# A change to a kernel

A Trainium2 kernel in Tile. Each change is traced through the code before it is run; then its result is given, and at the end why.

## The inputs

From the reference program:

~~~python
D_MODEL = 1024
BATCH = 1
SEQ = 256
DEPTH = 1
N_MIXERS = 3
CONF_CONV_WIDTH = 31
POOL_WINDOWS = (2, 4, 8, 16)
POOL_GROUPS = len(POOL_WINDOWS)
POOL_GROUP_DIM = D_MODEL // POOL_GROUPS
SHORT_CONV_WIDTH = 3
FFN_CONV_WIDTH = 3
D_FF = 2816
RMS_EPS = 1e-6
LN_EPS = 1e-5
N_A = (DEPTH + N_MIXERS - 1) // N_MIXERS
N_B = (DEPTH + N_MIXERS - 2) // N_MIXERS
N_C = (DEPTH + N_MIXERS - 3) // N_MIXERS
DEPTH_2 = 2
CHUNK = 64
N_MEM = 256
HEAD_DIM = 64
MIX_WIDTH = (D_MODEL * 3) // 4
N_MIX_HEADS = MIX_WIDTH // HEAD_DIM
MEM_WIDTH = D_MODEL - MIX_WIDTH
N_MEM_HEADS = MEM_WIDTH // HEAD_DIM
DECAY_LORA = 64
AAA_LORA = 64
GATE_LORA = 128
Q_BLOCK = 128
N_MIXERS_2 = 2
N_RWKV = (DEPTH_2 + 1) // 2
N_SB = DEPTH_2 // 2
ALPHA = (2 * DEPTH_2) ** 0.25
BETA = (8 * DEPTH_2) ** -0.25
LNX_EPS = 64e-5
RWKV_SHIFT = 3 * MIX_WIDTH + DECAY_LORA + AAA_LORA + GATE_LORA
RWKV_IN = RWKV_SHIFT + MEM_WIDTH
SB_IN = 3 * MIX_WIDTH + MEM_WIDTH
_drawn_inputs = setup_inputs
def setup_inputs(seed=0):
    out = dict(first_inputs(seed))
    for name, value in second_inputs(seed + 1).items():
        if name != "x":
            out[name + "_2"] = value
    return out
def setup_inputs(seed=0):
    import zlib
    import numpy as np
    out = dict(_drawn_inputs(seed))
    spreads = {}
    factors = {'norm_pre_mix': 3.3,
     'norm_post_mix': 3.123,
     'norm_post_ffn': 3.879,
     'a_pw1_b': 7.69,
     'a_dw_b': 4.049,
     'a_ln_g': 2.985,
     'a_ln_b': 8.0,
     'a_pw2_b': 5.195,
     'f_dw_b': 6.976,
     'rwkv_w_up_2': 8.0,
     'rwkv_k_k_2': 4.919,
     'rwkv_k_a_2': 2.982,
     'rwkv_lnx_g_2': 8.0,
     'rwkv_lnx_b_2': 8.0}
    for name, (base, spread) in spreads.items():
        noise = np.random.default_rng([zlib.crc32(name.encode()), seed]).standard_normal(out[name].shape)
        drawn = base * np.exp(spread * noise) if base else spread * noise
        out[name] = __import__('jax').numpy.asarray(drawn.astype(out[name].dtype))
    for name, factor in factors.items():
        out[name] = (out[name] * factor).astype(out[name].dtype)
    return out
~~~

## The kernel

This version passes the check below. Parts that the changes do not touch are left out, as marked.

~~~python
from contextlib import ExitStack
import numpy as np
import concourse.bass as bass
import concourse.tile as tile
from concourse import mybir
F32 = mybir.dt.float32
F32R = mybir.dt.float32r
AF = mybir.ActivationFunctionType
ALU = mybir.AluOpType
AX = mybir.AxisListType
PSUM = bass.MemoryType.PSUM
P = 128
T = 256
KD = 8
NF = 22
HD = 64
NP = 6
CW = 31
UNIT = 1024
N_PE_CONV = 5
RWKV_ORDER = [18, 19, 20, 21] + [j for g in range(3) for j in (
    6 + 2 * g, 7 + 2 * g, 2 * g, 2 * g + 1)] + list(range(12, 18))
ALPHA = 4.0 ** 0.25
RMS_EPS = 1e-6
LN_EPS = 1e-5
LNX_EPS = 64e-5
EXPM05 = float(np.exp(-0.5))
VECS = [
    ("c", 8), ("mod_b", 48), ("norm_pre_mix", 8), ("norm_post_mix", 8), ("norm_pre_ffn", 8),
    ("norm_post_ffn", 8), ("a_pw1_b", 16), ("a_dw_w", CW * 8), ("a_dw_b", 8), ("a_ln_g", 8),
# ... lines 31 to 40 left out
ALL = ("first", "ffn1", "rwkv", "ffn2", "ffn3", "sb", "ffn4")
# ... lines 42 to 45 left out
CONSTS_SB = [("tri", 128), ("negtri", 128), ("bias", 384)]
# ... lines 47 to 52 left out
NCONST = sum(c for _, c in CONSTS)
def constants():
# ... lines 55 to 72 left out
    c["bias"] = np.concatenate([b, np.zeros((P, P)), b], axis=1)
    c["scanm"] = np.broadcast_to((np.arange(T) % HD != 0)[None, :], (P, T))
    return [np.concatenate([np.asarray(c[n], np.float32).reshape(P, k) for n, k in l], axis=1)
            for l in (CONSTS, CONSTS_SB)]
def lay_out(inp, parts=ALL):
    def fm(a):
        return np.ascontiguousarray(a.T.reshape(KD, P, T).transpose(1, 0, 2).reshape(P, KD * T))
    def out_major(w):
        k, m = w.shape
        return w.reshape(KD, P, m // P, P).transpose(2, 1, 0, 3).reshape(m // P, P, UNIT)
    def k_major(w):
        return w.reshape(-1, P, UNIT)
    def moving(w):
        m = w.shape[1] // 256
        return w.reshape(2, 4, P, m, 256).transpose(3, 0, 2, 1, 4).reshape(2 * m, P, UNIT)
    def tail(w, n=4):
        return w[-n * P:].reshape(n, P, 4, 256).transpose(2, 1, 0, 3).reshape(4, P, UNIT)
    def square(w):
        return np.concatenate([k_major(w)[:4], tail(w)])
    def ffn(g, u, w):
        g, u, dn = out_major(g), out_major(u), k_major(w)
        o = []
        for j in range(NF):
            o += [g[j], u[j]]
            if 0 <= j - 2 < NF - 4:
                o.append(dn[j - 2])
        return np.concatenate([np.stack(o), tail(w)])
    d = {}
    d["x"] = fm(inp["x"][0])
    d["mem"] = fm(inp["mem_2"][0])
    d["vecs"] = np.concatenate(
        [np.ascontiguousarray(inp[n]).reshape(cols, P).T for n, cols in VECS], axis=1)
    d["lora"] = np.concatenate([
        np.concatenate([inp["rwkv_w_up_2"][0], inp["rwkv_a_up_2"][0]], axis=0),
# ... lines 107 to 118 stand in the diff
    kv = inp["w_mem_kv_2"]
    mem = list(out_major(kv[:, :256])) + list(moving(kv[:, 256:]))
    need_mem = "rwkv" in parts or "sb" in parts
    if need_mem:
        seq.append(mem[0])
    for i in range(2):
        for n in (1, 2):
            if f"ffn{2 * i + n}" in parts:
                seq += list(ffn(inp[f"ffn{n}_w_gate_2"][i], inp[f"ffn{n}_w_up_2"][i],
                                inp[f"ffn{n}_w_down_2"][i]))
            if n == 1 and i == 0 and need_mem:
                seq += mem[1:]
            if n == 1 and i == 0 and "rwkv" in parts:
                seq += list(out_major(inp["rwkv_w_in_2"][0])[RWKV_ORDER])
            if n == 1 and i == 1 and "sb" in parts:
# ... lines 134 to 136 left out
                seq += [qk[18], qk[19], qk[0], qk[6]]
                for p in range(3):
                    seq += list(val[2 * p:2 * p + 2])
                    if p < 2:
                        seq += [qk[1 + p], qk[7 + p]]
                seq += [qk[j] for p in range(3, NP) for j in (p, 6 + p)]
            if n == 1 and ("rwkv", "sb")[i] in parts:
                seq += list(square(inp["w_out_2"][i]))
    assert len(seq) % 2 == 0
    d["w"] = np.concatenate(seq, axis=1).reshape(P, -1, 2 * UNIT).transpose(1, 0, 2)
    d["consts"], d["consts_sb"] = constants()
    return {k: np.ascontiguousarray(v) for k, v in d.items()}
class Stream:
    def __init__(self, b, chunks):
        self.b = b
        self.chunks = chunks
        self.n_dma = 0
        self.n_split = 0
        self.n_use = 0
        self.half = []
        self.raw, self.parts = {}, {}
    def load(self, upto):
# ... lines 159 to 165 stand in the diff
        for _ in range(self.n_split, upto):
            assert not self.half
            self.split_hi()
            self.split_lo()
# ... lines 170 to 176 stand in the diff
        hi = b.whi.tile([P, UNIT], F32R, name="whi", tag="whi")
        b.nc.scalar.copy(out=hi, in_=raw)
        self.half.append((raw, hi))
    def split_lo(self):
        if not self.half:
            return
        b = self.b
        raw, hi = self.half.pop(0)
        lo = b.wlo.tile([P, UNIT], F32R, name="wlo", tag="wlo")
        b.nc.vector.tensor_tensor(out=lo, in0=raw, in1=hi.bitcast(F32), op=ALU.subtract)
        self.parts[self.n_split] = (hi, lo)
        self.n_split += 1
        if self.n_split % 2 == 0:
            i = self.n_split // 2 - 1
            self.raw.pop(i)
            self.load(i + 1 + b.RAW)
    def take(self, ahead=True):
        u = self.n_use
# ... lines 195 to 210 stand in the diff
    NT = 4
    WARM = 6
    WARM0 = 12
    def __init__(self, ctx, tc, dr, out, parts):
        self.tc, self.nc, self.dr, self.out = tc, tc.nc, dr, out
        self.parts = parts
        self.npool = 0
        e = ctx.enter_context
        self.const = e(tc.tile_pool(name="const", bufs=1))
        self.wraw = e(tc.tile_pool(name="wraw", bufs=self.RAW))
        self.whi = e(tc.tile_pool(name="whi", bufs=self.LEAD + 2))
        self.wlo = e(tc.tile_pool(name="wlo", bufs=self.LEAD + 2))
        self.act = e(tc.tile_pool(name="act", bufs=1))
        self.ps_gu = e(tc.tile_pool(name="ps_gu", bufs=2, space=PSUM))
        self.xr = self.act.tile([P, KD, T], F32, name="xr")
        self.xh = self.act.tile([P, KD, T], F32R, name="xh")
        self.xl = self.act.tile([P, KD, T], F32R, name="xl")
        self.ys = self.act.tile([P, KD, 2, T], F32, name="ys")
# ... lines 229 to 232 left out
    def vec(self, name, i=0, n=1):
        o = VOFF[name] + i
        return self.vecs[:, o:o + n]
# ... lines 236 to 238 left out
    def pool(self, name, space=None, bufs=1, **kw):
        if space is not None:
            kw["space"] = space
        self.npool += 1
        return self.tc.tile_pool(name=f"{name}{self.npool}", bufs=bufs, reuse_waits="tile", **kw)
# ... lines 244 to 254 left out
    def preload(self, func):
        self.nc.scalar.activation(out=self.dummy, in_=self.one1, func=func)
    def fill_gap(self):
        if self.fillers:
            self.fillers.pop(0)()
        else:
            self.keep_warm(self.WARM0)
    def keep_warm(self, n):
        w = self.stream.parts.get(self.stream.n_use)
# ... lines 264 to 266 left out
        for _ in range(n):
            self.nc.tensor.matmul(ps[:, 0, :], lhsT=w[0][:, 0:P], rhs=w[0][:, 0:T], start=True,
                                  stop=True, skip_group_check=True)
    def pump(self, us):
        while us > 0 and self.bg:
            cost, fn = self.bg.pop(0)
            fn()
            us -= cost
    def mm3(self, out, wh, wl, xh, xl, start, stop):
        mm = self.nc.tensor.matmul
        mm(out, lhsT=wh, rhs=xh, start=start, stop=False, skip_group_check=True)
        mm(out, lhsT=wh, rhs=xl, start=False, stop=False, skip_group_check=True)
        mm(out, lhsT=wl, rhs=xh, start=False, stop=stop, skip_group_check=True)
    def gemm_out(self, ps, xh, xl):
        for _ in self.gemm_out_parts(ps, xh, xl):
            pass
    def gemm_out_parts(self, ps, xh, xl):
        wh, wl = self.stream.take()
        for k in range(KD):
            c = slice(k * P, k * P + P)
            self.mm3(ps, wh[:, c], wl[:, c], xh[:, k, :], xl[:, k, :], k == 0, k == KD - 1)
            if k % 2 and k < KD - 1:
                yield 0.66, 1.1 if k == 1 else 0.0, 0.0
    def gemm_outs(self, banks, xh, xl):
        mm = self.nc.tensor.matmul
        ws = [self.stream.take() for _ in range(2 * len(banks))]
        for k in range(KD):
            c = slice(k * P, k * P + P)
            for q in range(3):
                for i, (wh, wl) in enumerate(ws):
                    mm(banks[i // 2][:, i % 2, :], lhsT=(wh, wl, wh)[q][:, c],
                       rhs=(xh, xh, xl)[q][:, k, :], start=k == 0 and q == 0 and i % 2 == 0,
                       stop=k == KD - 1 and q == 2, skip_group_check=True)
    def gemm_tok(self, ps, xh, xl, u):
        mm = self.nc.tensor.matmul
        wh, wl = self.stream.take()
        for m in range(4):
            k = 4 * u + m
            c = slice(m * T, m * T + T)
            for i in range(2):
                t = slice(i * P, i * P + P)
                mm(ps[:, i, :], lhsT=xh[:, k, t], rhs=wh[:, c], start=k == 0 and i == 0, stop=False,
                   skip_group_check=True)
                mm(ps[:, i, :], lhsT=xh[:, k, t], rhs=wl[:, c], start=False, stop=False,
                   skip_group_check=True)
                mm(ps[:, i, :], lhsT=xl[:, k, t], rhs=wh[:, c], start=False, stop=k == KD - 1,
                   skip_group_check=True)
    def gemm_acc(self, acc, ah, al, first):
        wh, wl = self.stream.take()
        for o in range(KD):
            c = slice(o * P, o * P + P)
            self.mm3(acc[o // 2][:, o % 2, :], wh[:, c], wl[:, c], ah, al, first and o % 2 == 0, False)
    def gemm_tail(self, acc, his, los, st, on_tiles):
        def tile(w, b, o, i):
            c = slice((2 * i + o) * P, (2 * i + o) * P + P)
            self.mm3(acc[b][:, o, :], w[0][:, c], w[1][:, c], his[i], los[i], False,
                     i == self.NT - 1)
        for b in range(2):
            w = self.stream.take(False)
            for _ in range(1 + b):
                self.stream.split_hi()
# ... lines 328 to 333 left out
            self.stream.split_lo()
        ws = [self.stream.take(False) for _ in range(2)]
        self.stream.split_hi()
        for k in (4, 6, 5, 7):
# ... lines 338 to 342 left out
            if k == 4:
                self.stream.split_lo()
# ... lines 345 to 350 left out
        self.stream.split_lo()
    def gemm_square(self, st, on_tiles):
        acc = [self.acc_tile(i) for i in range(4)]
        n = KD - self.NT
        for k in range(n):
            self.gemm_acc(acc, self.xh[:, k, :], self.xl[:, k, :], k == 0)
        self.gemm_tail(acc, [self.xh[:, k, :] for k in range(n, KD)],
                       [self.xl[:, k, :] for k in range(n, KD)], st, on_tiles)
    def split_act(self, hi, lo, src):
        self.nc.scalar.copy(out=hi, in_=src)
        self.nc.vector.tensor_tensor(out=lo, in0=src, in1=hi.bitcast(F32), op=ALU.subtract)
    def setup(self):
        nc = self.nc
        c = self.const
        self.vecs = c.tile([P, NV], F32, name="vecs")
        nc.sync.dma_start(out=self.xr.rearrange("p k t -> p (k t)"), in_=self.dr["x"])
        nc.scalar.dma_start(out=self.vecs, in_=self.dr["vecs"])
        if "first" in self.parts:
            self.cact = self.act.tile([P, UNIT], F32, name="cact")
            nc.scalar.dma_start(out=self.cact, in_=self.dr["c"].to_broadcast([P, UNIT]))
        self.inv = c.tile([P, 1], F32, name="inv")
        nc.vector.memset(self.inv, 1.0 / 1024)
# ... lines 373 to 378 stand in the diff
            nc.vector.memset(self.epst[e], e)
        if self.need_mem:
            self.memk = c.tile([P, 2, T], F32, name="memk")
            self.memv = c.tile([P, 2, T], F32, name="memv")
        self.cst = c.tile([P, NCONST], F32, name="cst")
        nc.scalar.dma_start(out=self.cst, in_=self.dr["consts"])
    def apply_tiles(self):
        return ((0, 1), (1, 2), (2, 4), (4, 6), (6, 8))
    def ln_out(self, bc, g, b):
        nc = self.nc
        groups = self.apply_tiles()
        def norm(i, q):
            if i < len(groups):
                k0, k1 = groups[i]
                y = self.ys[:, k0:k1, 0, :]
                nc.vector.tensor_tensor(out=y, in0=y, in1=bc[:, q:q + 1, :].to_broadcast([P, k1 - k0, T]),
                                        op=ALU.add if q else ALU.mult)
        norm(0, 0)
        for i, (k0, k1) in enumerate(groups):
            norm(i, 1)
            for k in range(k0, k1):
                if not self.last:
                    nc.scalar.activation(out=self.xh[:, k, :], in_=self.ys[:, k, 0, :],
                                         func=AF.Identity, scale=g[:, k:k + 1], bias=b[:, k:k + 1])
                nc.vector.tensor_scalar(out=self.xr[:, k, :], in0=self.ys[:, k, 0, :],
# ... lines 404 to 409 left out
            else:
                nc.vector.tensor_tensor(out=self.xl[:, k0:k1, :], in0=self.xr[:, k0:k1, :],
                                        in1=self.xh[:, k0:k1, :].bitcast(F32), op=ALU.subtract)
    def rms_scale(self, bc, src, pairs=None):
        nc = self.nc
        for k0, k1 in pairs or self.apply_tiles():
            nc.vector.tensor_tensor(out=self.ys[:, k0:k1, 0, :], in0=src[:, k0:k1, :],
                                    in1=bc[:, 0:1, :].to_broadcast([P, k1 - k0, T]), op=ALU.mult)
            yield k0, k1
    def modulate(self, k0, k1, g, sh):
        for k in range(k0, k1):
            y = self.ys[:, k, 0, :]
            self.nc.vector.tensor_scalar(out=y, in0=y, scalar1=g[:, k:k + 1], scalar2=sh[:, k:k + 1],
                                         op0=ALU.mult, op1=ALU.add)
        self.split_act(self.xh[:, k0:k1, :], self.xl[:, k0:k1, :], self.ys[:, k0:k1, 0, :])
    def mod_mult(self, raw):
        r = raw.rearrange("p (a k) -> p a k", a=2)
        self.nc.vector.tensor_tensor(out=r, in0=r, in1=self.cact.unsqueeze(1).to_broadcast([P, 2, UNIT]),
                                     op=ALU.mult)
    def mod_sum(self, raw, tiles):
        for h, j in enumerate(tiles):
            r = raw[:, h * UNIT:(h + 1) * UNIT]
            self.nc.scalar.activation(out=r, in_=r, func=AF.Copy, accum_out=self.mod[:, j:j + 1])
# ... lines 433 to 448 stand in the diff
        if not self.need_mem:
            return
        nc = self.nc
        self.memp = ExitStack()
        mp = self.memp.enter_context(self.pool("memp", side="right"))
        self.mh = mp.tile([P, KD, T], F32R, name="mh")
        self.ml = mp.tile([P, KD, T], F32R, name="ml")
        with self.pool("mem") as lp:
            m = lp.tile([P, KD, T], F32, name="m")
            nc.sync.dma_start(out=m.rearrange("p k t -> p (k t)"), in_=self.dr["mem"])
# ... lines 459 to 481 left out
    def ffn(self, conv, st, on_tiles):
        self.mark("ffn")
        with self.pool("ffn") as self.fp:
            first = [self.acc_tile(2), self.acc_tile(3)]
            self.gemm_outs(first, self.xh, self.xl)
            hs = [self.ffn_gate(gu, j, conv) for j, gu in enumerate(first)]
            acc = None
            for j in range(2, NF):
                gu = self.gu_tile()
                for o in range(2):
                    self.gemm_out(gu[:, o, :], self.xh, self.xl)
                if acc is None:
                    acc = [self.acc_tile(i) for i in range(4)]
                if j - 2 < NF - self.NT:
                    self.gemm_acc(acc, *hs.pop(0), j == 2)
                hs.append(self.ffn_gate(gu, j, conv))
                self.pump(2.0)
            self.preload(AF.Sqrt)
            self.mark("ffn tail")
            self.gemm_tail(acc, [h[0] for h in hs], [h[1] for h in hs], st, on_tiles)
    def ffn_gate(self, gu, j, conv):
        nc = self.nc
        h = self.fp.tile([P, T], F32, name="h", tag="h", bufs=2)
        hh = self.fp.tile([P, T], F32R, name="hh", tag="hh", bufs=self.NT + 1)
        hl = self.fp.tile([P, T], F32R, name="hl", tag="hl", bufs=self.NT + 1)
        sg = self.fp.tile([P, T], F32, name="sg", tag="sg", bufs=2)
        if conv:
            u = self.fp.tile([P, 2, T], F32, name="u", tag="u", bufs=2)
            for s in range(2):
                f = j + s * NF
                nc.scalar.activation(out=u[:, s, :], in_=gu[:, s, :], func=AF.Identity,
                                     scale=self.vec("f_dw_w", 2 * 2 * NF + f),
                                     bias=self.vec("f_dw_b", f))
                for tap, sh in ((1, 1), (0, 2)):
                    nc.vector.scalar_tensor_tensor(
                        out=u[:, s, sh:], in0=gu[:, s, :T - sh],
                        scalar=self.vec("f_dw_w", tap * 2 * NF + f), in1=u[:, s, sh:], op0=ALU.mult,
                        op1=ALU.add)
            nc.scalar.activation(out=sg, in_=u[:, 0, :], func=AF.Silu)
            nc.vector.tensor_tensor(out=h, in0=u[:, 1, :], in1=sg, op=ALU.mult)
        else:
            nc.scalar.activation(out=sg, in_=gu[:, 0, :], func=AF.Silu)
            nc.vector.tensor_tensor(out=h, in0=gu[:, 1, :], in1=sg, op=ALU.mult)
        self.split_act(hh, hl, h)
        return hh, hl
# ... lines 527 to 602 stand in the diff
        ul = cp.tile([P, max(npe, 1), CW - 1 + T], F32R, name="ul")
        nc.vector.memset(uh[:, :, :CW - 1].bitcast(F32), 0.0)
        nc.vector.memset(ul[:, :, :CW - 1].bitcast(F32), 0.0)
        def conv_dve(j, i):
            y = self.ys[:, j, 0, :]
            def first():
                nc.vector.tensor_scalar(out=y, in0=upad[:, i, 0:T], scalar1=self.vec("a_dw_w", j),
                                        scalar2=self.vec("a_dw_b", j), op0=ALU.mult, op1=ALU.add)
            def tap(t):
                nc.vector.scalar_tensor_tensor(out=y, in0=upad[:, i, t:t + T],
                                               scalar=self.vec("a_dw_w", t * 8 + j), in1=y,
                                               op0=ALU.mult, op1=ALU.add)
            self.bg.append((0.2, first))
            for t in range(1, CW):
                self.bg.append((0.33, lambda t=t: tap(t)))
            self.bg.append((0.0, lambda: st.add(j, j + 1)))
        for j in order:
            gu = banks[j]
            sg = cp.tile([P, T], F32, name="sg", bufs=2)
            nc.scalar.activation(out=sg, in_=gu[:, 1, :], func=AF.Sigmoid,
                                 bias=self.vec("a_pw1_b", 8 + j))
            if j < ndv:
                u = upad[:, j, CW - 1:]
            else:
                u = cp.tile([P, T], F32, name="uf", bufs=2)
            nc.vector.scalar_tensor_tensor(out=u, in0=gu[:, 0, :], scalar=self.vec("a_pw1_b", j),
                                           in1=sg, op0=ALU.add, op1=ALU.mult)
            if j < ndv:
                conv_dve(j, j)
            else:
                self.split_act(uh[:, j - ndv, CW - 1:], ul[:, j - ndv, CW - 1:], u)
        self.mod_later(8, 20)
        self.mark("conv")
# ... lines 636 to 649 stand in the diff
        while len(self.bg) > 12:
            self.pump(0.1)
        self.preload(AF.Sqrt)
        bc = st.finish(LN_EPS, AF.Silu)
        for k0, k1 in self.apply_tiles():
            n = k1 - k0
            y = self.ys[:, k0:k1, 0, :]
            for q, op in ((0, ALU.mult), (1, ALU.add)):
                nc.vector.tensor_tensor(out=y, in0=y, in1=bc[:, q:q + 1, :].to_broadcast([P, n, T]),
                                        op=op)
            for k in range(k0, k1):
                nc.scalar.activation(out=self.ys[:, k, 0, :], in_=self.ys[:, k, 0, :], func=AF.Silu,
                                     scale=self.vec("a_ln_g", k), bias=self.vec("a_ln_b", k))
            self.split_act(self.xh[:, k0:k1, :], self.xl[:, k0:k1, :], y)
        self.mark("pw2")
        st = Norm(self, False)
        def on_tiles(k0, k1, ps):
            for k in range(k0, k1):
                nc.scalar.activation(out=self.ys[:, k, 0, :], in_=ps[:, k - k0, :], func=AF.Identity,
                                     bias=self.vec("a_pw2_b", k))
            self.pump(2.0)
        self.preload(AF.Sqrt)
        self.gemm_square(st, on_tiles)
        self.pump(1000)
        self.mod_bias(16, 24)
        gg = self.const.tile([P, KD], F32, name="ggm")
        nc.vector.tensor_tensor(out=gg, in0=self.mod[:, 16:24], in1=self.vec("norm_post_mix", 0, 8),
                                op=ALU.mult)
        g1 = self.const.tile([P, KD], F32, name="g1f")
        nc.vector.scalar_tensor_tensor(out=g1, in0=self.mod[:, 32:40], scalar=1.0,
                                       in1=self.vec("norm_pre_ffn", 0, 8), op0=ALU.add, op1=ALU.mult)
        self.mark("rms post")
        bc = st.finish(RMS_EPS, None)
        st = Norm(self, False)
        for k0, k1 in self.rms_scale(bc, self.ys[:, :, 0, :]):
# ... lines 685 to 687 left out
        bc = st.finish(RMS_EPS, AF.Silu)
        for k0, k1 in self.rms_scale(bc, self.xr):
            self.modulate(k0, k1, g1, self.mod[:, 24:32])
    def rms_add(self, k0, k1, gg):
        for k in range(k0, k1):
            self.nc.vector.scalar_tensor_tensor(out=self.xr[:, k, :], in0=self.ys[:, k, 0, :],
                                                scalar=gg[:, k:k + 1], in1=self.xr[:, k, :],
                                                op0=ALU.mult, op1=ALU.add)
    def conv_ffn(self):
        nc = self.nc
        self.mod_later(20, 24)
        st = Norm(self, False)
        def on_tiles(k0, k1, ps):
            nc.scalar.copy(out=self.ys[:, k0:k1, 0, :], in_=ps)
        self.ffn(True, st, on_tiles)
        self.pump(1000)
        self.mod_bias(40, 8)
        gg = self.const.tile([P, KD], F32, name="ggf")
        nc.vector.tensor_tensor(out=gg, in0=self.mod[:, 40:48], in1=self.vec("norm_post_ffn", 0, 8),
                                op=ALU.mult)
        self.mark("ffn norm")
        bc = st.finish(RMS_EPS, AF.Silu)
        for k0, k1 in self.rms_scale(bc, self.ys[:, :, 0, :]):
            self.rms_add(k0, k1, gg)
            self.split_act(self.xh[:, k0:k1, :], self.xl[:, k0:k1, :], self.xr[:, k0:k1, :])
    def residual(self, scale):
        def on_tiles(k0, k1, ps):
            self.nc.vector.scalar_tensor_tensor(out=self.ys[:, k0:k1, 0, :], in0=self.xr[:, k0:k1, :],
                                                scalar=scale, in1=ps, op0=ALU.mult, op1=ALU.add)
        return on_tiles
    def ln_end(self, st, eps, li, func):
        bc = st.finish(eps, func)
        self.ln_out(bc, self.vec("ln_g_2", li * 8, 8), self.vec("ln_b_2", li * 8, 8))
    def swiglu_ln(self, li, func):
        st = Norm(self, True)
        self.ffn(False, st, self.residual(2 * ALPHA))
        self.mark("ffn norm")
        self.last = li == 5
        self.ln_end(st, 4 * LN_EPS, li, func)
    def mixer_ln(self, li):
        st = Norm(self, True)
        self.preload(AF.Sqrt)
        self.mark("wout")
        self.gemm_square(st, self.residual(ALPHA))
        self.mark("mix norm")
# ... lines 733 to 740 stand in the diff
        self.last = False
        self.stream = Stream(self, self.chunks())
# ... lines 743 to 752 stand in the diff
                    self.conv_ffn()
            else:
                self.open_memory()
                for b in range(4):
                    self.split_act(self.xh[:, 2 * b:2 * b + 2, :], self.xl[:, 2 * b:2 * b + 2, :],
                                   self.xr[:, 2 * b:2 * b + 2, :])
            for layer in range(2):
                mix = ("rwkv", "sb")[layer]
                if f"ffn{1 + 2 * layer}" in self.parts:
# ... lines 762 to 764 left out
                if mix in self.parts:
# ... lines 766 to 773 left out
                if f"ffn{2 + 2 * layer}" in self.parts:
                    self.swiglu_ln(3 * layer + 2, AF.Silu)
# ... lines 776 to 778 left out
class Norm:
# ... lines 780 to 784 left out
    def square(self, k0, k1, src=None):
        b = self.b
        y = b.ys[:, k0:k1, 0, :] if src is None else src
        b.nc.scalar.activation(out=b.ys[:, k0:k1, 1, :], in_=y, func=AF.Square)
    def sum(self, k0, k1, eng):
        b, q = self.b, self.q
        for k in range(k0, k1):
            t = b.ys[:, k]
            self.n += 1
            if eng is None or self.n > KD - 2:
                self.rest.append(t)
# ... lines 796 to 799 left out
                if out is None:
                    out = b.tmp.tile([P, 2, T], F32, name="nsum", tag=f"nsum{len(self.sums)}")
                e = b.nc.vector if eng == "dve" else b.nc.gpsimd
                e.tensor_tensor(out=out[:, q:2, :], in0=prev[:, q:2, :], in1=t[:, q:2, :], op=ALU.add)
                self.sums[eng] = (out, out)
    def add(self, k0, k1, src=None, eng="pool"):
        self.square(k0, k1, src)
        self.sum(k0, k1, eng)
    def merge(self):
# ... lines 809 to 815 stand in the diff
        sums = [t for t, _ in self.sums.values()]
        srcs = self.rest[:-1] + sums[-1:] + self.rest[-1:]
        fresh = True
        for i, s in enumerate(srcs):
            for q in range(self.q, 2):
                for h in range(2):
# ... lines 822 to 828 stand in the diff
        if self.mean:
            msq = b.tmp.tile([P, 2], F32, name="msq", tag="msq")
            nc.scalar.activation(out=msq, in_=st[:, 0, :], func=AF.Square)
            for h in range(2):
                m = msq[:, h:h + 1]
                nc.vector.scalar_tensor_tensor(out=sd[:, h:h + 1], in0=st[:, 1, h:h + 1], scalar=m,
                                               in1=m, op0=ALU.max, op1=ALU.subtract)
            nc.scalar.activation(out=sd, in_=sd, func=AF.Sqrt, bias=b.epst[eps])
        else:
            nc.scalar.activation(out=sd, in_=st[:, 1, :], func=AF.Sqrt, bias=b.epst[eps])
        if func is not None:
            b.preload(func)
        nc.vector.reciprocal(out=r[:, 0, :], in_=sd)
        bc = b.ps_st.tile([P, 2, T], F32, name="bc", tag="bc")
        for q in range(2 if self.mean else 1):
            if q:
                nc.vector.scalar_tensor_tensor(out=r[:, 1, :], in0=st[:, 0, :], scalar=-1.0,
                                               in1=r[:, 0, :], op0=ALU.mult, op1=ALU.mult)
            for h in range(2):
                nc.tensor.transpose(bc[:, q, h * P:h * P + P],
                                    in_=r[:, q, h:h + 1].to_broadcast([P, P]), identity=b.k("ident"))
        b.keep_warm(b.WARM)
        return bc
class Mixer:
# ... lines 853 to 860 left out
        while not all(self.free[n] for n in names):
# ... lines 862 to 867 left out
    def add(self, gen, prio=1):
        self.tasks.append([prio, self.now, gen])
        self.tasks.sort(key=lambda t: t[0])
    def idle(self, us):
        n = int(us / 0.11)
        if n:
            w = self.b.stream.parts[self.b.stream.n_use][0]
            pw = self.dump()
            for _ in range(n):
                self.nc.tensor.matmul(pw[:, :T], lhsT=w[:, 0:P], rhs=w[:, 0:T], start=True,
                                      stop=True, skip_group_check=True)
    def weave(self, main):
        self.now = self.dve = 0.0
        self.add(main, 5)
        while self.tasks:
            for t in list(self.tasks):
# ... lines 884 to 901 left out
            else:
                later = [t[1] for t in self.tasks if t[1] > self.now]
                assert later, "tasks wait for each other"
                self.idle(min(later) - self.now)
                self.now = min(later)
    def mem_attention(self, spot):
        nc, b, mp = self.nc, self.b, self.mp
        ident = b.k("ident")
        for tl in range(2):
            yield from self.acquire("norm")
            for h in range(2):
                r = slice(h * HD, h * HD + HD)
                sc = self.ps().rearrange("p (a m) -> p a m", a=2)
                for a in range(2):
                    nc.tensor.matmul(sc[:, a, :], lhsT=self.mq[r, tl, a * P:a * P + P],
                                     rhs=b.memk[r, tl, :], start=a == 0, stop=True,
                                     skip_group_check=True)
                nmx = mp.tile([P, 2], F32, name="nmx", bufs=2)
                nc.vector.tensor_reduce(out=nmx, in_=sc, axis=AX.X, op=ALU.max)
                nc.vector.tensor_scalar(out=nmx, in0=nmx, scalar1=-0.125, scalar2=None, op0=ALU.mult)
                ex = mp.tile([P, 2, T], F32, name="mex", tag="os")
                sm = mp.tile([P, 2], F32, name="msm", bufs=2)
                for a in range(2):
                    nc.scalar.activation(out=ex[:, a, :], in_=sc[:, a, :], func=AF.Exp, scale=0.125,
                                         bias=nmx[:, a:a + 1], accum_out=sm[:, a:a + 1])
# ... lines 927 to 949 left out
        for tl in range(2):
            b.split_act(b.xh[:, 6 + tl, :], b.xl[:, 6 + tl, :], spot[tl])
class Rwkv(Mixer):
# ... lines 953 to 961 left out
    def rsqrt(self, x, n):
        nc, mp = self.nc, self.mp
        I32 = mybir.dt.int32
        y = mp.tile([P, n], F32, name="rsy", bufs=2)
        t = mp.tile([P, n], F32, name="rst", bufs=2)
# ... lines 967 to 970 left out
        for _ in range(3):
# ... lines 972 to 977 left out
    def shifted(self, z, ps, mu, slot):
        nc, b = self.nc, self.b
        m = self.mpad[:, slot, :]
        nc.scalar.activation(out=m[:, 1:], in_=ps, func=AF.Copy, scale=b.vec("rwkv_mu_2", mu))
        nc.vector.scalar_tensor_tensor(out=z, in0=ps, scalar=self.omm[:, mu:mu + 1], in1=m[:, :T],
                                       op0=ALU.mult, op1=ALU.add)
    def work(self, name, shape, bufs=1, tag=None):
        return self.mp.tile([P] + shape, F32, name=name, tag=tag or name, bufs=bufs)
    def project(self):
        nc, b, mp = self.nc, self.b, self.mp
        self.omm = mp.tile([P, 20], F32, name="omm")
        nc.vector.tensor_scalar(out=self.omm, in0=b.vec("rwkv_mu_2", 0, 20), scalar1=-1.0,
                                scalar2=1.0, op0=ALU.mult, op1=ALU.add)
        self.omka = mp.tile([P, NP], F32, name="omka")
        nc.vector.tensor_scalar(out=self.omka, in0=b.vec("rwkv_k_a_2", 0, NP), scalar1=-1.0,
                                scalar2=1.0, op0=ALU.mult, op1=ALU.add)
        ys = b.ys.rearrange("p k a t -> p (k a) t")
# ... lines 995 to 997 left out
        nc.scalar.dma_start(out=lora, in_=b.dr["lora"][:, :768])
        self.lora_g = mp.tile([P, 768], F32, name="lora_g")
        nc.scalar.dma_start(out=self.lora_g, in_=b.dr["lora"][:, 768:])
        self.sgw, self.aa, dwa, self.dg = ys[:, 0:NP], ys[:, NP:2 * NP], ys[:, 12], ys[:, 13]
        self.mq = ys[:, 14:16]
# ... lines 1003 to 1005 left out
        banks = [self.ps().rearrange("p (a t) -> p a t", a=2) for _ in range(2)]
        b.gemm_outs(banks, b.xh, b.xl)
# ... lines 1008 to 1011 left out
        b.preload(AF.Sigmoid)
        nc.scalar.activation(out=self.dg, in_=self.dg, func=AF.Sigmoid)
# ... lines 1014 to 1017 left out
        for g in range(3):
            for name, first in (("zk", 6), ("zr", 0)):
                gu = b.gu_tile()
                z = self.work(name, [2, T], 2)
                yield from b.gemm_out_parts(gu[:, 0, :], b.xh, b.xl)
                yield 0.66, 0.0, 0.0
                yield from b.gemm_out_parts(gu[:, 1, :], b.xh, b.xl)
                for q in range(2):
                    self.shifted(z[:, q, :], gu[:, q, :], first + 2 * g + q, q)
                if first:
# ... lines 1028 to 1031 left out
        for g in range(3):
            gv = b.gu_tile()
            yield from b.gemm_out_parts(gv[:, 0, :], b.xh, b.xl)
            yield 0.66, 0.0, 0.0
            yield from b.gemm_out_parts(gv[:, 1, :], b.xh, b.xl)
# ... lines 1037 to 1042 left out
    def lora(self, lora, dwa):
        nc, b = self.nc, self.b
        yield 0.0, 0.0, 1.5
        for g in range(3):
            for r, dst, bias in ((slice(0, HD), self.sgw, "rwkv_w0_2"),
                                 (slice(HD, P), self.aa, "rwkv_a0_2")):
                for p in (2 * g, 2 * g + 1):
# ... lines 1050 to 1052 left out
                    nc.scalar.activation(out=dst[:, p, :], in_=ps, func=AF.Sigmoid,
                                         bias=b.vec(bias, p))
# ... lines 1055 to 1070 left out
    def prepare(self, g, zk):
# ... lines 1072 to 1078 left out
        for q in range(2):
            nc.scalar.activation(out=sq[:, q, :], in_=zk[:, q, :], func=AF.Square,
                                 scale=b.vec("rwkv_k_k_2", pairs[q]))
# ... lines 1082 to 1086 left out
        nc.gpsimd.tensor_tensor(out=sg, in0=L, in1=sg, op=ALU.subtract)
# ... lines 1088 to 1090 left out
        nc.scalar.activation(out=ar[:, :, 1, :], in_=L3, func=AF.Exp, scale=-EXPM05)
        nc.scalar.activation(out=L, in_=L, func=AF.Exp, scale=EXPM05)
        nc.scalar.activation(out=sg, in_=sg, func=AF.Exp, scale=-EXPM05)
# ... lines 1094 to 1104 left out
        for q in range(2):
            nc.scalar.activation(out=k2[:, q, :], in_=a2[:, q, :], func=AF.Identity,
                                 scale=b.vec("rwkv_k_a_2", pairs[q]),
                                 bias=self.omka[:, pairs[q]:pairs[q] + 1])
# ... lines 1109 to 1112 left out
        zr = self.zr.pop(g)
# ... lines 1114 to 1121 left out
        for q in range(2):
            nc.vector.scalar_tensor_tensor(out=kk[:, q, :], in0=zk[:, q, :],
                                           scalar=b.vec("rwkv_k_k_2", pairs[q]), in1=rnb[:, q, :],
# ... lines 1125 to 1131 left out
        for q in range(2):
            nc.vector.scalar_tensor_tensor(out=rk[:, q, :], in0=zr[:, q, :],
                                           scalar=b.vec("rwkv_r_k_2", pairs[q]), in1=k2[:, q, :],
# ... lines 1135 to 1144 left out
    def group(self, g, ar, kb, pc):
# ... lines 1146 to 1178 left out
        for s in LEVELS:
# ... lines 1180 to 1187 left out
            if s < 32:
# ... lines 1189 to 1194 left out
                tt(out=low(D), in0=low(D), in1=low(dp), op=ALU.subtract)
                nc.vector.transpose(out=Z, in_=D)
                yield 1.4, 0.93, -0.6
            else:
# ... lines 1199 to 1202 left out
                tt(out=Z, in0=Z, in1=dp, op=ALU.subtract)
# ... lines 1204 to 1228 left out
        for q in range(2):
            nc.scalar.activation(out=bon[:, q, :], in_=bon[:, q, :], func=AF.Identity,
                                 bias=b.vec("rwkv_lnx_b_2", pairs[q]))
        op = self.po.tile([P, 2, T], F32, name="op", tag="op")
        for c in range(4):
# ... lines 1234 to 1255 left out
            if c < 3:
                sp = self.ps().rearrange("p (q f) -> p q f", f=HD)[:, :2]
                for q in range(2):
# ... lines 1259 to 1263 left out
                    if c:
                        sd = work("sd", [2, HD], 2)
                        nc.scalar.activation(out=sd, in_=S[:, q], func=AF.Copy, scale=pcc)
# ... lines 1267 to 1322 left out
class StickBreaking(Mixer):
# ... lines 1324 to 1331 left out
    def project(self):
# ... lines 1333 to 1338 left out
        ys = b.ys.rearrange("p k a t -> p (k a) t")
# ... lines 1340 to 1429 left out
    def attend(self, z, e):
        nc = self.nc
        mm = nc.tensor.matmul
        nt = self.sbk["negtri"]
# ... lines 1434 to 1437 left out
        nc.vector.scalar_tensor_tensor(out=e, in0=z, scalar=0.0, in1=self.sbk["bias"], op0=ALU.min,
                                       op1=ALU.add)
# ... lines 1440 to 1455 left out
def build_kernel(tc, dr, out, parts=ALL):
    with ExitStack() as ctx:
        Builder(ctx, tc, dr, out, parts).build()
def kernel(**inputs):
# ... lines 1460 to 1463 left out
    dr = {k: nc.dram_tensor(f"in_{k}", a.shape, mybir.dt.from_np(a.dtype), kind="ExternalInput").ap()
# ... lines 1465 to 1472 left out
~~~

## The check

Each version is built for the chip and then run in the instruction-level simulator with its race detector on. The run must end, and the outputs must be finite and agree with the reference within bounds. A version can fail by a data race, a semaphore race, a deadlock, NaN or inf, wrong values, a read of memory that it has not written, or a refusal by the build. The simulator fills memory that was never written with NaN and refuses most reads of bytes that still belong to an earlier tile. Tile gives a tile its slot at its first write; tiles of one tag take their slots in the order in which the code first writes them, while other ready work may be reordered; a deadlock over slots is found when the kernel is built.

## Change 1, to the kernel above

~~~diff
--- before.py
+++ after.py
@@ -107,12 +107,12 @@
         inp["rwkv_g_up_2"][0]], axis=1)
     d["c"] = inp["c"]
     mod = inp["mod_w"][0].T.reshape(48, P, UNIT)
-    d["mod"] = mod[16:].reshape(16, 2, P, UNIT).transpose(0, 2, 1, 3).reshape(16, P, 2 * UNIT)
+    mod = mod[[j for k in range(KD) for j in (k, KD + k)] + list(range(2 * KD, 48))]
+    d["mod"] = mod.reshape(24, 2, P, UNIT).transpose(0, 2, 1, 3).reshape(24, P, 2 * UNIT)
     seq = []
     if "first" in parts:
         pw1 = inp["a_pw1_w"][0].reshape(KD, P, 2, UNIT)
-        for k in range(KD):
-            seq += [mod[k], mod[KD + k], pw1[k, :, 0], pw1[k, :, 1]]
+        seq += [pw1[k, :, h] for k in range(KD) for h in range(2)]
         seq += list(square(inp["a_pw2_w"][0]))
         fu = inp["f_up_w"][0]
         seq += list(ffn(fu[:, :NF * P], fu[:, NF * P:], inp["f_down_w"][0]))
@@ -159,7 +159,7 @@
         b = self.b
         while self.n_dma < min(upto, len(self.chunks)):
             t = b.wraw.tile([P, 2 * UNIT], F32, name="wraw", tag="wraw")
-            b.nc.sync.dma_start(out=t, in_=self.chunks[self.n_dma][0])
+            b.nc.sync.dma_start(out=t, in_=self.chunks[self.n_dma])
             self.raw[self.n_dma] = t
             self.n_dma += 1
     def split(self, upto):
@@ -170,7 +170,7 @@
     def split_hi(self):
         b = self.b
         i, h = divmod(self.n_split + len(self.half), 2)
-        if i >= len(self.chunks) or not self.chunks[i][1]:
+        if i >= len(self.chunks):
             return
         self.load(i + 1)
         raw = self.raw[i][:, h * UNIT:(h + 1) * UNIT]
@@ -195,16 +195,6 @@
         self.split(u + 1 + (self.b.LEAD if ahead else 0))
         self.n_use += 1
         return self.parts.pop(u)
-    def take_raw(self):
-        i = (self.n_split + len(self.half)) // 2
-        assert not self.chunks[i][1]
-        self.load(i + 1)
-        return self.raw.pop(i)
-    def raw_done(self):
-        assert self.n_split == self.n_use and not self.half
-        self.n_use += 2
-        self.n_split += 2
-        self.load(self.n_use // 2 + self.b.RAW)
 class Builder:
     RAW = 3
     LEAD = 4
@@ -373,6 +363,7 @@
         self.one1 = c.tile([P, 1], F32, name="one1")
         nc.vector.memset(self.one1, 1.0)
         self.dummy = c.tile([P, 1], F32, name="dummy")
+        self.preload(AF.Sqrt)
         self.epst = {}
         for e in (RMS_EPS, LN_EPS, 4 * LN_EPS):
             self.epst[e] = c.tile([P, 1], F32, name=f"eps{len(self.epst)}")
@@ -433,16 +424,18 @@
     def mod_bias(self, first, n):
         m = self.mod[:, first:first + n]
         self.nc.vector.tensor_tensor(out=m, in0=m, in1=self.vec("mod_b", first, n), op=ALU.add)
-    def mod_load(self, i):
-        raw = self.modp.tile([P, 2 * UNIT], F32, name="mraw", tag="mraw")
-        self.nc.sync.dma_start(out=raw, in_=self.dr["mod"][i - 8])
-        return raw
+    def mod_load(self, n):
+        for i in range(self.n_mod, min(self.n_mod + n, 24)):
+            raw = self.modp.tile([P, 2 * UNIT], F32, name="mraw", tag="mraw")
+            self.nc.sync.dma_start(out=raw, in_=self.dr["mod"][i])
+            self.mod_raw.append(raw)
+            self.n_mod += 1
     def mod_later(self, first, last):
         def chunk(i):
-            raw = self.next_mod
+            raw = self.mod_raw.pop(0)
             self.mod_mult(raw)
             self.mod_sum(raw, (2 * i, 2 * i + 1))
-            self.next_mod = self.mod_load(i + 1) if i + 1 < 24 else None
+            self.mod_load(1)
         for i in range(first, last):
             self.bg.append((2.2, lambda i=i: chunk(i)))
     def open_memory(self):
@@ -527,76 +520,78 @@
     def conformer(self, cp):
         nc = self.nc
         self.mod = self.const.tile([P, 48], F32, name="mod")
-        nc.scalar.activation(out=self.cact, in_=self.cact, func=AF.Silu)
         st = Norm(self, False)
         for k in range(KD):
             st.add(k, k + 1, self.xr[:, k:k + 1, :], None)
-        bc = st.finish(RMS_EPS, AF.Sigmoid)
+        bc = st.finish(RMS_EPS, AF.Silu, False)
+        nc.scalar.activation(out=self.cact, in_=self.cact, func=AF.Silu)
+        self.preload(AF.Sigmoid)
         for k in range(KD):
             nc.vector.scalar_tensor_tensor(out=self.ys[:, k, 0, :], in0=self.xr[:, k, :],
                                            scalar=self.vec("norm_pre_mix", k), in1=bc[:, 0, :],
                                            op0=ALU.mult, op1=ALU.mult)
-        nt = 16
+        nt, nparts = 8, 4
         wdh = cp.tile([P, CW * 8], F32R, name="wdh")
         wdl = cp.tile([P, CW * 8], F32R, name="wdl")
         self.split_act(wdh, wdl, self.vec("a_dw_w", 0, CW * 8))
         diags = []
         def diag(i, part):
             j = KD - N_PE_CONV + i
-            t0, t1 = (0, nt) if part == 0 else (nt, CW)
+            t0, t1 = part * nt, min(part * nt + nt, CW)
             d = []
             for nm, w in (("dgh", wdh), ("dgl", wdl)):
-                t = cp.tile([P, nt, P], F32R, name=nm, tag=nm, bufs=2)
+                t = cp.tile([P, nt, P], F32R, name=nm, tag=nm, bufs=3)
                 col = w.rearrange("p (t j) -> p t j", j=8)[:, t0:t1, j:j + 1].bitcast(F32)
                 nc.gpsimd.affine_select(out=t[:, :t1 - t0, :], in_=col.to_broadcast([P, t1 - t0, P]),
                                         pattern=[[0, t1 - t0], [-1, P]], compare_op=ALU.is_equal,
                                         fill=0.0, base=0, channel_multiplier=1)
                 d.append(t)
             return d, t0, t1
-        todo = [(i, part) for i in range(N_PE_CONV) for part in range(2)]
-        for _ in range(2):
+        todo = [(i, part) for i in range(N_PE_CONV) for part in range(nparts)]
+        for _ in range(3):
             if todo:
                 diags.append(diag(*todo.pop(0)))
         self.mark("pw1")
         scb = self.const.tile([P, KD], F32, name="scb")
         nc.vector.tensor_scalar(out=scb, in0=self.vec("mod_b", 8, 8), scalar1=1.0, scalar2=None,
                                 op0=ALU.add)
+        npe, ndv = N_PE_CONV, KD - N_PE_CONV
+        order = sorted(range(KD), key=lambda j: (j - ndv, 0) if j >= ndv else (j, 1))
         banks = [self.acc_tile(i) for i in range(4)] + [self.gu_tile(), self.gu_tile()] + [
             self.ps_st.tile([P, 2, T], F32, name=nm, tag=nm) for nm in ("st", "bc")]
         def pw1(k):
             ws = [self.stream.take(False) for _ in range(2)]
             xh, xl = self.xh[:, k, :], self.xl[:, k, :]
-            for j in range(KD):
+            for j in order:
                 c = slice(j * P, j * P + P)
                 for o, (wh, wl) in enumerate(ws):
                     self.mm3(banks[j][:, o, :], wh[:, c], wl[:, c], xh, xl, k == 0 and o == 0,
                              k == KD - 1)
         for k in range(KD + 1):
-            for _ in range(2 if k else 0):
+            if k:
+                self.stream.split_hi()
                 self.stream.split_hi()
             if k < KD:
-                raw = self.stream.take_raw()
+                raw = self.mod_raw.pop(0)
                 self.mod_mult(raw)
+            if k:
+                j = k - 1
+                y, sh, sc = self.ys[:, j, 0, :], self.mod[:, j:k], self.mod[:, KD + j:KD + k]
+                nc.vector.tensor_tensor(out=sh, in0=sh, in1=self.vec("mod_b", j), op=ALU.add)
+                nc.vector.tensor_tensor(out=sc, in0=sc, in1=scb[:, j:k], op=ALU.add)
+                nc.scalar.activation(out=self.xh[:, j, :], in_=y, func=AF.Identity, scale=sc, bias=sh)
+            if k < KD:
                 self.mod_sum(raw, (k, KD + k))
-            for _ in range(2 if k else 0):
+            if k:
                 self.stream.split_lo()
-            if k:
-                pw1(k - 1)
+                self.stream.split_lo()
+                nc.vector.tensor_scalar(out=y, in0=y, scalar1=sc, scalar2=sh, op0=ALU.mult, op1=ALU.add)
+                nc.vector.tensor_tensor(out=self.xl[:, j, :], in0=y, in1=self.xh[:, j, :].bitcast(F32),
+                                        op=ALU.subtract)
+                pw1(j)
             if k < KD:
-                self.stream.raw_done()
-                sh, sc = self.mod[:, k:k + 1], self.mod[:, KD + k:KD + k + 1]
-                nc.vector.tensor_tensor(out=sh, in0=sh, in1=self.vec("mod_b", k), op=ALU.add)
-                nc.vector.tensor_tensor(out=sc, in0=sc, in1=scb[:, k:k + 1], op=ALU.add)
-                y = self.ys[:, k, 0, :]
-                nc.scalar.activation(out=self.xh[:, k, :], in_=y, func=AF.Identity, scale=sc, bias=sh)
-                nc.vector.tensor_scalar(out=y, in0=y, scalar1=sc, scalar2=sh, op0=ALU.mult, op1=ALU.add)
-                nc.vector.tensor_tensor(out=self.xl[:, k, :], in0=y, in1=self.xh[:, k, :].bitcast(F32),
-                                        op=ALU.subtract)
-        self.next_mod = self.mod_load(8)
+                self.mod_load(1)
         st = Norm(self, True)
-        npe, ndv = N_PE_CONV, KD - N_PE_CONV
-        order = [j for i in range(4) for j in (ndv + i, i) if j < KD and (j >= ndv or i < ndv)]
-        order += [j for j in range(KD) if j not in order]
         upad = cp.tile([P, max(ndv, 1), CW - 1 + T], F32, name="upad")
         nc.vector.memset(upad[:, :, :CW - 1], 0.0)
         uh = cp.tile([P, max(npe, 1), CW - 1 + T], F32R, name="uh")
@@ -636,14 +631,14 @@
         for i in range(npe):
             j = ndv + i
             cv = self.acc_tile(i % 4)[:, 0, :]
-            for part in range(2):
+            for part in range(nparts):
                 (dh, dl), t0, t1 = diags.pop(0)
                 for t in range(t0, t1):
                     self.mm3(cv, dh[:, t - t0, :], dl[:, t - t0, :], uh[:, i, t:t + T],
                              ul[:, i, t:t + T], t == 0, t == CW - 1)
                 if todo:
                     diags.append(diag(*todo.pop(0)))
-                self.pump(4.8)
+                self.pump(2.4)
             nc.scalar.activation(out=self.ys[:, j, 0, :], in_=cv, func=AF.Identity,
                                  bias=self.vec("a_dw_b", j))
             st.add(j, j + 1)
@@ -733,8 +728,7 @@
         self.ln_end(st, LN_EPS, li, AF.Silu)
     def chunks(self):
         w = self.dr["w"]
-        raw = range(0, 2 * KD, 2) if "first" in self.parts else ()
-        return [(w[i], i not in raw) for i in range(w.shape[0])]
+        return [w[i] for i in range(w.shape[0])]
     def build(self):
         nc = self.nc
         self.need_mem = "rwkv" in self.parts or "sb" in self.parts
@@ -743,10 +737,17 @@
         with self.tc.manual_schedule():
             self.mark("setup")
             self.setup()
-            self.stream.load(self.RAW)
+            self.n_mod, self.mod_raw = 0, []
+            if "first" not in self.parts:
+                self.stream.load(self.RAW)
             self.enter_dense()
             if "first" in self.parts:
-                with self.pool("modp", None, 2) as self.modp:
+                with self.pool("modp", None, 3) as self.modp:
+                    self.mod_load(1)
+                    for i in range(2):
+                        self.mod_load(1)
+                        self.stream.load(i + 1)
+                    self.stream.load(3)
                     with self.pool("conf") as cp:
                         self.conformer(cp)
                     self.open_memory()
@@ -809,7 +810,7 @@
         sums = [t[:, self.q:2, :] for t, _ in self.sums.values()]
         if len(sums) == 2:
             self.b.nc.vector.tensor_tensor(out=sums[1], in0=sums[0], in1=sums[1], op=ALU.add)
-    def finish(self, eps, func):
+    def finish(self, eps, func, ahead=True):
         b, nc = self.b, self.b.nc
         assert self.n == KD
         st = b.ps_st.tile([P, 2, 2], F32, name="st", tag="st")
@@ -822,7 +823,8 @@
                     nc.tensor.matmul(st[:, q, h:h + 1], lhsT=s[:, q, h * P:h * P + P], rhs=b.inv,
                                      start=fresh, stop=i == len(srcs) - 1, skip_group_check=True)
                     fresh = False
-        b.stream.split(b.stream.n_use + b.LEAD)
+        if ahead:
+            b.stream.split(b.stream.n_use + b.LEAD)
         b.fill_gap()
         sd = b.tmp.tile([P, 2], F32, name="sd", tag="sd")
         r = b.tmp.tile([P, 2, 2], F32, name="rn", tag="rn")
~~~

### Trace

1. Hunks in order.
- `lay_out`: `d["mod"]` holds all 24 chunks, the first 8 as pairs (k, 8+k); `seq` loses the 16 mod units.
- `Stream.load`, `split_hi`, `chunks`: the raw flag goes; `take_raw` and `raw_done` are removed.
- `setup`: a Sqrt preload on `dummy`.
- `mod_load(n)`, `mod_later`: a queue `mod_raw`, counter `n_mod`, tag `mraw`.
- `conformer`: Silu of `cact` moves after `finish`; `dgh`/`dgl` become `[P, 8, P]`, bufs 3, four parts; `order` changes and drives `pw1`; the k loop is delayed by one trip; `pump(2.4)`.
- `build`: `modp` bufs 2 to 3; interleaved first loads.
- `finish`: flag `ahead`.

2. Layout. `mod` has 48 units; the index list has 16 + 32 = 48 entries, reshaped to 24 chunks of two. Chunk k<8 holds (k, 8+k), matching `mod_sum(raw, (k, KD + k))`. Chunk i≥8 holds units 2i, 2i+1, matching `mod_sum(raw, (2 * i, 2 * i + 1))` with `dr["mod"][i]`. `seq` shrinks by 16, so its parity holds. Chunk k of `w` is `pw1[k, :, 0]`, `pw1[k, :, 1]`.

3. Preload in `setup`. `one1` is memset just above; `dummy` is only written. Legal on ScalarE, SBUF to SBUF.

4. Does `mraw` ever need a fourth slot? Build loads chunks 0, 1, 2: three slots. Trip k=0 pops chunk 0, `mod_mult` and `mod_sum` use it, then `mod_load(1)` writes chunk 3 into the slot whose readers are already traced. Trip 4: pops 4, loads 7. Trip 7: pops 7, loads 10, so `n_mod` = 11 and the queue is 8, 9, 10. `mod_later(8, 20)` and `(20, 24)` pop 8 to 23 in order; chunk 20 loads 23, after which `range(24, 24)` is empty. Each pop finds an entry, and each load follows the last reader of the slot it takes.

5. Stream counters in the first `finish`. `ahead=False` skips the split, so `n_split` = 0 and `parts` is empty. `fill_gap` or `keep_warm` call `parts.get(0)`, which gives None; the handling lies in lines 264 to 266, left out. In the old code chunk 0 was raw, so `split_hi` returned early and `parts` was empty at the same point: the state reaching those lines is identical.

6. Stream in the k loop. k=1: `split_hi` twice, i = 0 with h = 0, 1; `split_lo` twice gives `n_split` = 2, pops `raw[0]` and calls `load(0 + 1 + 3)`, which writes chunk 3 after both readers of chunk 0. `take(False)`: u=0 calls `split(1)`, `range(2, 1)` empty; u=1 likewise. k=8: units 14, 15, chunk 7, `load(11)`. `half` is empty after every trip, so later `assert not self.half` holds. `whi`/`wlo` have 6 slots and two are taken per trip, freed by `pw1`.

7. Can the sync queue deadlock between `mraw` and `wraw` loads? Trace order: mod3 (trip 0), w3, mod4 (trip 1), w4, mod5 and so on. Each load waits only for instructions traced before it, and every instruction waits on data traced before it. A cycle would need a wait on a later instruction; none is formed. The removed `raw_done` carried one `load`, now replaced by the `mod_load(1)` in the k loop; the one in `split_lo` stays.

8. Who writes `mod[:, j]` and `mod[:, 8+j]` before the read? Trip k=j runs `mod_sum(raw, (k, KD + k))`; trip j+1 adds `mod_b` and `scb` to them once. j = 0 at k=1, j = 7 at k=8; slices `j:k` have width 1. In trip k the activation reads columns j, 8+j, while `mod_sum` writes k, 8+k: disjoint. `xh[:, j]` is written from `y` on ScalarE before the in-place `tensor_scalar` on `y`; Tile tracks that write-after-read. `xl[:, j]` follows, then `pw1(j)`. `sc`, `sh`, `y` are defined in the same trip.

9. `cact`: the Silu is traced after `finish` and before the first `mod_mult` at k=0; it is applied once. The preloads only write `dummy`.

10. `order`. ndv = 3: keys j=3 (0,0), j=0 (0,1), j=4 (1,0), j=1, j=5, j=2, j=6 (3,0), j=7 (4,0). Result 3, 0, 4, 1, 5, 2, 6, 7. The old formula gave 3, 0, 4, 1, 5, 2, 6 and then 7: the same list. In `pw1` each j has its own `[P, 2, T]` fp32 tile, 2 KiB, one bank. The Trainium skill page "PSUM — Partial Sum Buffer" states that a first matmul clears the written-bits of its whole bank only, so `k == 0 and o == 0` clears once per bank and o=1 overwrites on clear bits, whatever the order across banks.

11. The `st` and `bc` tags. `banks[6]`, `banks[7]` are first written in `pw1(0)` at k=1; the earlier `bc` is last read by the eight `scalar_tensor_tensor` calls traced before the loop. The `acc_tile` and `gu_tile` first writes now run 3, 0, 4, 1, 5, 2; the two `gu` tiles (4, 5) keep their order and fit bufs 2. `acc_tile` is left out; all four are live together in any order, so four slots exist for them.

12. Diagonals. Parts: 0–8, 8–16, 16–24, 24–31 (`min(32, 31)`), 20 entries. Three are built first, filling bufs 3. In the loop the fourth is traced after the matmuls that read the first; the last `todo` is popped at step 17 of 20, and steps 18 to 20 drain `diags`. `t - t0` stays below `t1 - t0`, so row 7 of the last part is neither written nor read. `t == 0` starts and `t == 30` stops the group. The `affine_select` operands are unchanged but for counts.

13. Pump. Four times 2.4 equals two times 4.8 per tile; the leftover is drained by `while len(self.bg) > 12`. `bg` holds three conv lists then 12 mod chunks, so all `st.add` calls run before `finish` asserts `n == KD`. `bg` totals about 30 + 26 = 56 against 48 pumped, so fewer than 12 may remain, which also satisfies it.

14. Space. `modp` grows by one 8 KiB slot per partition. `dgh`+`dgl` fall from 2×2×8 KiB = 32 KiB to 2×3×4 KiB = 24 KiB, so inside `conformer` the net is zero. During `open_memory` and `conv_ffn` the extra 8 KiB stays: printed tiles give `wraw` 24, `whi`+`wlo` 48, `act` 8+8+8+16+4 = 44, `modp` 24, `memp` 16, `mem` 8, ffn about 18, totalling 182 KiB plus constants and `tmp`, which are left out. The conformer phase holds `conf` at about 24 + 3.4 + 11.4 + 6 = 45 KiB, comparable to those 42 KiB; in the old conformer phase `modp` 16 + `conf` 53 = 69 KiB fitted, and the new later phase needs at most 24 + 42 = 66 KiB.

15. Weighing. No step reached a fault. The riskiest new access is the refill of an `mraw` slot, closed by `self.mod_load(1)` standing after `mod_sum` in both the loop and `chunk`; next is the delayed read of `mod[:, j:k]`, closed by `mod_sum` of the previous trip. The remaining doubt is SBUF placement of the larger `modp`, which step 14 bounds below an earlier peak. The forecast is a pass.

Verdict before the run: it passes the check (chance of passing: 85 in 100).

### Result

The version passed the check.

## Why change 1 passed

A near version deadlocked:

~~~text
DeadlockException: Deadlock detected!
Tile mraw_1503 (needed by I-1504, InstDMACopy from kernel.py::430) is waiting for a slot of tag 'mraw' (without tag= or offset=, a tile's tag is its name) of pool 'modp4' (bufs=3); all of that tag's slots are held by mraw_1433, mraw_1469, mraw_1474.
If the tiles on a line above must be live at the same time, raise bufs= for their tag or give some of them another tag.
  line 1469, in kernel: with tile.TileContext(nc) as tc:
~~~

From that version to this one:

~~~diff
--- before.py
+++ after.py
@@ -557,6 +557,5 @@
                                 op0=ALU.add)
         npe, ndv = N_PE_CONV, KD - N_PE_CONV
-        order = [j for i in range(4) for j in (ndv + i, i) if j < KD and (j >= ndv or i < ndv)]
-        order += [j for j in range(KD) if j not in order]
+        order = sorted(range(KD), key=lambda j: (j - ndv, 0) if j >= ndv else (j, 1))
         banks = [self.acc_tile(i) for i in range(4)] + [self.gu_tile(), self.gu_tile()] + [
             self.ps_st.tile([P, 2, T], F32, name=nm, tag=nm) for nm in ("st", "bc")]
@@ -591,5 +590,6 @@
                                         op=ALU.subtract)
                 pw1(j)
-            self.mod_load(1)
+            if k < KD:
+                self.mod_load(1)
         st = Norm(self, True)
         upad = cp.tile([P, max(ndv, 1), CW - 1 + T], F32, name="upad")
~~~

The weak place is tag `mraw`, three slots. The rule comes from the message: a tile waits while all slots of its tag are held. Three loads precede the loop, so for its slot not to wait on readers traced after it, each `self.mod_load(1)` must follow a pop. `if k < KD:` ensures this: 8 pops, 8 loads, queue 8, 9, 10, and chunk i loads i+3 into its own freed slot.

Unguarded, trip k=8 loads without a pop, and chunk i loads i+4. Chunk 19 then loads 23 while 20, 21, 22 are unread. Their readers come from `self.mod_later(20, 24)`, behind weight loads queued on `nc.sync` after the stuck load. The message names no chunk. mraw_1503 is likely 23 and mraw_1433, mraw_1469, mraw_1474 likely 20 to 22: the gaps 36, 5, 29 fit pumps ending on chunk 16, then 17 and 18, then 19. A deadlock found while building gives no program.

The `sorted(range(KD), ...)` line also matters. The old formula yields 3, 0, 4, 1, 5, 2, 6, 3, 7. The old kernel only recomputed the gate of tile 3. `pw1` now iterates `order`, so bank 3 would accumulate twice for k = 1 to 7 (not run). The passing version lists each j once. The simulator pass settles nothing about the chip.

The trace in hindsight. Step 4 decided it: `n_mod` = 11, queue 8, 9, 10. It never named the guard `if k < KD:`; step 15 credited only the position after `mod_sum`.

Step 10 is false: "the same list". At i=3, j=3 meets `j >= ndv`, so the old list has nine entries, with 3 twice. Its new list is right.

Step 13 is false: "the leftover is drained by". Pumps overshoot, and `bg` (56.7) empties at pump 18 of 20.

Steps 5 (`keep_warm`), 11 (`acc_tile`) and 14 (constants, `tmp`) rested on left-out lines. The pass settles these and the SBUF fit for the check.

To carry over. When prefetch loads of a tag run from a loop with an extra drain trip, count loads against pops on that trip, and follow the depth to the last load before a long gap in its readers. When an index list starts to drive PSUM accumulation, expand it and check for repeats.
